# A change to a kernel

A Trainium2 kernel in Tile. Each change is traced through the code before it is run; then its result is given, and at the end why.

## The inputs

From the reference program:

~~~python
D_MODEL = 1024
BATCH = 1
SEQ = 1024
DEPTH = 1
CTX_LEN = 256
GRID_W = 64
D_MIX = D_MODEL
DN_HEAD_DIM = 128
DN_WIDTH = D_MIX // 2
DN_HEADS = DN_WIDTH // DN_HEAD_DIM
DN_CHUNK = 64
RG_WIDTH = D_MIX - DN_WIDTH
RG_BLOCKS = 8
RG_BLOCK_DIM = RG_WIDTH // RG_BLOCKS
RG_C = 8.0
CONV_K = 4
CONV_PAD_L = 2
N_GROUPS = 4
EXPERTS_PER_GROUP = 8
N_EXPERTS = N_GROUPS * EXPERTS_PER_GROUP
TOP_K = 2
D_EXPERT = D_MODEL // 4
DEEP_ALPHA = (2 * DEPTH) ** 0.25
DEEP_BETA = (8 * DEPTH) ** -0.25
LN_EPS = 1e-5
NORM_EPS = 1e-6
SPLITS = (3 * DN_WIDTH, 4 * DN_WIDTH, 4 * DN_WIDTH + 2 * DN_HEADS, 4 * DN_WIDTH + 4 * DN_HEADS,
          4 * DN_WIDTH + 4 * DN_HEADS + RG_WIDTH)
D_IN = 4 * DN_WIDTH + 4 * DN_HEADS + 2 * RG_WIDTH
kernel_name = "hybrid_deltanet_rglru_hmoe_dit"
_first_inputs = setup_inputs
_narrow_inputs = setup_inputs
~~~

The reference program's inputs, by name, type and shape:

~~~text
x: float32 [1, 1024, 1024]
c: float32 [1, 1024]
ctx: float32 [1, 256, 1024]
c_ctx: float32 [1024]
w_ada: float32 [1, 1024, 6144]
b_ada: float32 [1, 6144]
w_in: float32 [1, 1024, 3088]
conv_qkv_w: float32 [1, 4, 1536]
dn_a_log: float32 [1, 2, 4]
dn_dt_bias: float32 [1, 2, 4]
dn_onorm_w: float32 [1, 128]
rg_conv_w: float32 [1, 4, 512]
rg_conv_b: float32 [1, 512]
rg_wa: float32 [1, 2, 8, 64, 64]
rg_ba: float32 [1, 2, 512]
rg_wi: float32 [1, 2, 8, 64, 64]
rg_bi: float32 [1, 2, 512]
rg_lambda: float32 [1, 2, 512]
w_out: float32 [1, 1024, 1024]
ln_g: float32 [1, 2, 1024]
ln_b: float32 [1, 2, 1024]
router_wg: float32 [1, 1024, 4]
router_bg: float32 [1, 4]
router_we: float32 [1, 1024, 32]
router_be: float32 [1, 32]
w_e_gate: float32 [1, 32, 1024, 256]
w_e_up: float32 [1, 32, 1024, 256]
w_e_down: float32 [1, 32, 256, 1024]
~~~

## The kernel

This version passes the check below. Parts that the changes do not touch are left out, as marked.

~~~python
from contextlib import ExitStack
import numpy as np
import concourse.bass as bass
import concourse.tile as tile
from concourse import mybir
from concourse.masks import make_identity
from concourse._compat import with_exitstack
F32 = mybir.dt.float32
F32R = mybir.dt.float32r
I32 = mybir.dt.int32
AF = mybir.ActivationFunctionType
ALU = mybir.AluOpType
AX = mybir.AxisListType
PSUM = bass.MemoryType.PSUM
DRAM = bass.MemoryType.DRAM
P = 128
D = 1024
KT = D // P
NL = 1024
NC_ = 256
NT = NL + NC_
LN_EPS = 1e-5
# ... lines 23 to 27 left out
ORDER = [21, 5, 23, 11, 17, 6, 12, 0, 13, 18, 1, 7, 8, 14, 4, 19, 2, 10, 15, 3, 16, 22, 20, 9]
def plan():
    blocks, runs = [], {}
    for b, pieces in enumerate(SHAPE):
        o = 0
        blocks.append([])
        for r, n in pieces:
            blocks[-1].append((r, o, n))
# ... lines 36 to 38 left out
            else:
                run.append([b * 128 + o, n])
            o += n
    ranks = []
    for r in range(32):
        (base, s1), (base2, n2) = (runs[r] + [[runs[r][0][0] + runs[r][0][1], 0]])[:2]
        assert len(runs[r]) <= 2
        ranks.append((base, s1, base2 - s1 - base, s1 + n2))
    several = [b for b, p in enumerate(blocks) if len(p) > 1]
    assert several == list(range(several[0], len(blocks)))
    only = np.full((4, len(several), 128), 8192, dtype=np.float32)
    for j, b in enumerate(several):
        for i, (r, o, n) in enumerate(blocks[b]):
            only[i, j, o:o + n] = 0
    return blocks, ranks, several[0], np.ascontiguousarray(only.transpose(2, 0, 1).reshape(128, -1))
BLOCKS, RANKS, ONE, ONLY = plan()
NBLK = len(BLOCKS)
NF = 4
PRI = 200
HFB, HIA, LOP = 4, (0, 2, 4, 6), ()
LNA, LNP, ADAN = (3, 7), (), 9
LNV, RAWX = 0, 0
B_SQ, B_H2, B_Z, B_Y, B_HT = 2, 2, 3, 2, 1
NB = 4
XB, YH = 3, 12
WDVE, RY = (0, 1, 2, 3), 1
SQA, ORP, ZP, YLP = set(range(6, 8)), set(range(0, 8)), set(range(0, 8)), set(range(4, 8))
YB = 3
# ... lines 67 to 72 stand in the diff
         router_wg, router_bg, router_we, router_be, w_e_gate, w_e_up, w_e_down, ranks, only, out):
    nc = tc.nc
    cst = ctx.enter_context(tc.tile_pool(name="cst", bufs=1))
    cas = ExitStack()
    ca = cas.enter_context(tc.tile_pool(name="ca", bufs=1))
    psx = [None, None, 0, 0]
    def psum_phase(nm, nj):
        if psx[0]:
            psx[0].close()
        psx[0] = ExitStack()
        psx[1] = psx[0].enter_context(tc.tile_pool(name=f"ps{nm}{nj}", bufs=1, space=PSUM, reuse_waits="tile"))
        psx[2:] = nm, nj
    psum_phase(*PA['PM'])
    hps = ExitStack()
    hp = hps.enter_context(tc.tile_pool(name="hp", bufs=1, side="right"))
    early = ExitStack()
    sb = early.enter_context(tc.tile_pool(name="early", bufs=1))
# ... lines 90 to 93 left out
    little = [cst, 2]
    def small(shape, name):
        return little[0].tile(shape, F32, name=name, tag=name, bufs=little[1])
    def rsqrt(o, v, n, add=0.0, kind=""):
        p = o.shape[0]
        u = small([p, n], "rs_u" + kind)
        w = small([p, n], "rs_w" + kind)
        t = small([p, n], "rs_t" + kind)
        nc.vector.tensor_scalar(u, v, float(add), 1e-37, op0=ALU.add, op1=ALU.max)
        nc.vector.tensor_scalar(o.bitcast(I32), u.bitcast(I32), -0.5, float(0x5F1FFFF9), op0=ALU.mult, op1=ALU.add)
        nc.vector.tensor_scalar_mul(u, u, -0.5)
        nc.vector.tensor_tensor(w, o, o, op=ALU.mult)
        nc.vector.scalar_tensor_tensor(w, w, 2 * 0.703952253, u, op0=ALU.mult, op1=ALU.mult)
        nc.vector.scalar_tensor_tensor(o, w, 0.703952253 * 2.38924456, o, op0=ALU.add, op1=ALU.mult)
        nc.vector.tensor_tensor(w, o, o, op=ALU.mult)
        nc.vector.tensor_tensor(w, w, u, op=ALU.mult)
        nc.vector.tensor_scalar(t, w, 1.5, 2.5, op0=ALU.mult, op1=ALU.add)
        nc.vector.tensor_tensor(w, t, w, op=ALU.mult)
        nc.vector.scalar_tensor_tensor(o, w, 1.875, o, op0=ALU.add, op1=ALU.mult)
    half = cst.tile([P, 4], F32, name="half")
    nc.gpsimd.memset(half, -0.5)
    def rsqrt_pool(o, v, mul, add, kind=""):
        n = o.shape[1]
        u, w = small([P, n], "rp_u" + kind), small([P, n], "rp_w" + kind)
        if isinstance(add, float):
            nc.gpsimd.tensor_scalar(u, v, mul, add, op0=ALU.mult, op1=ALU.add)
        else:
            nc.gpsimd.tensor_scalar(u, v, mul, None, op0=ALU.mult)
            nc.gpsimd.tensor_tensor(u, u, add, op=ALU.add)
        nc.gpsimd.tensor_tensor(o, u, half[:, 0:n], op=ALU.pow)
        nc.gpsimd.tensor_tensor(w, o, o, op=ALU.mult)
        nc.gpsimd.tensor_tensor(w, w, u, op=ALU.mult)
        nc.gpsimd.tensor_scalar(w, w, -0.5, 1.5, op0=ALU.mult, op1=ALU.add)
        nc.gpsimd.tensor_tensor(o, o, w, op=ALU.mult)
    def paired(t, t0, n):
        if t0 < 1024:
            v = t[:, 0:NL].rearrange("p (a r c) -> p a r c", r=4, c=64)
            return [v[:, :, 0:4:3, :] if t0 == 0 else v[:, ::-1, 2:0:-1, :]]
        v = t[:, NL:NT].rearrange("p (r c) -> p r c", c=64)
        return [v[:, 0:4:3, :], v[:, 2:0:-1, :]]
    ident = cst.tile([P, P], F32, name="ident")
    make_identity(nc, ident)
    sel32 = ca.tile([P, 32], F32, name="sel32")
    nc.vector.tensor_reduce(sel32, ident.rearrange("p (g r) -> p r g", r=32), axis=AX.X, op=ALU.add)
    selb = ca.tile([P, P], F32, name="selb")
    nc.vector.tensor_copy(selb, sel32[:, 0:1].to_broadcast([P, P]))
# ... lines 140 to 143 left out
    def later(s, after):
        tc.add_manual_dep(s.ins, after.ins.name, mybir.DependencyInfo(mybir.DependencyClass.Sync, mybir.DependencyReason.SCHED_ONLY), reason="needed sooner")
# ... lines 146 to 154 left out
    def ada_rows(n):
        w = sb.tile([P, KT, 512], F32, name="wada", tag="wada", bufs=2)
        ada.append(nc.sync.dma_start(w, w_ada_v[:, :, n * 512:(n + 1) * 512]))
        if n == 0:
            for t in (8, 9):
                xt[t] = sb.tile([P, D], F32, name="xt", tag="xt", bufs=6)
# ... lines 161 to 181 left out
    for t in range(4):
        xt[t] = sb.tile([P, D], F32, name="xt", tag="xt", bufs=6)
        later(nc.scalar.dma_start(xt[t], x[0, t * P:(t + 1) * P, :]), ada[2])
    xw = sb.tile([P, 4, D], F32, name="xw", tag="wada", bufs=2)
# ... lines 186 to 188 left out
    nc.vector.tensor_tensor(modc, pmod[:, 0:32].rearrange("p (j s) -> p j s", s=2), bc_[:, 0:16, None].to_broadcast([P, 16, 2]), op=ALU.add)
# ... lines 190 to 197 left out
    for tiles in ((8, 9), (0, 1), (2, 3), (4, 5), (6, 7)):
        mv = sb.tile([P, 2, 2], F32, name="mv", tag="mv", bufs=3)
        for j in range(2):
            st = sb.tile([P, 2, 6], F32, name="st", tag="st", bufs=3)
            for q in range(2):
                nc.vector.bn_stats(st[:, q, :], xt[tiles[j]][:, q * 512:(q + 1) * 512])
            nc.vector.bn_aggr(mv[:, j, :], st)
        rs = sb.tile([P, 2], F32, name="rs", tag="rs", bufs=3)
        if tiles[0] < LNV:
            rsqrt(rs, mv[:, :, 1], 2, LN_EPS, "a")
        else:
            rsqrt_pool(rs, mv[:, :, 1], 1.0, LN_EPS, "a")
        for j in range(2):
            t = tiles[j]
            if t in LNA:
                nb = sb.tile([P, 1], F32, name="nb", tag="nb", bufs=3)
                nc.gpsimd.tensor_tensor(nb, mv[:, j, 0:1], rs[:, j:j + 1], op=ALU.mult)
                nc.gpsimd.tensor_scalar(nb, nb, -1.0, None, op0=ALU.mult)
                nc.scalar.activation(xt[t], xt[t], AF.Identity, bias=nb, scale=rs[:, j:j + 1])
            else:
                (nc.gpsimd if t in LNP else nc.vector).tensor_scalar(xt[t], xt[t], mv[:, j, 0:1], rs[:, j:j + 1], op0=ALU.subtract, op1=ALU.mult)
    for gi, (tiles, t0) in enumerate((((8, 9), 1024), ((0, 1, 2, 3), 0), ((4, 5, 6, 7), 512))):
        nt = len(tiles)
        N = nt * P
        s = 0 if t0 < 1024 else 1
        pbd = pj()
        for k in range(KT):
            pt = pm()
            for i, t in enumerate(tiles):
                nc.tensor.transpose(pt[:, i * P:(i + 1) * P], xt[t][:, k * P:(k + 1) * P], ident)
            hf = sb.tile([P, 512], F32, name="hf", tag="hf", bufs=HFB)
            nc.scalar.activation(hf[:, :N], pt[:, :N], AF.Identity, bias=modc[:, k, s:s + 1], scale=modc[:, 8 + k, s:s + 1])
            if k in HIA:
                nc.scalar.activation(hhi[gi][:, k, :], pt[:, :N], AF.Identity, bias=modc[:, k, s:s + 1], scale=modc[:, 8 + k, s:s + 1])
            else:
                nc.gpsimd.tensor_copy(hhi[gi][:, k, :], hf[:, :N])
            (nc.gpsimd if k in LOP else nc.vector).tensor_tensor(hlo[gi][:, k, :], hf[:, :N], hhi[gi][:, k, :].bitcast(F32), op=ALU.subtract)
            g = k % 4
            nc.tensor.matmul(pbd[32 * g:32 * g + 32, :N], wbd[:, k, :], hf[:, :N], start=k < 4, stop=k >= 4)
        d_ = paired(rb, t0, N)
# ... lines 238 to 256 left out
    nc.scalar.dma_start(dtb[:, 0, :], dn_dt_bias[0:1].rearrange("o d h -> o (d h)").to_broadcast([P, 8]))
    nc.scalar.dma_start(dtb[:, 1, :], dn_a_log[0:1].rearrange("o d h -> o (d h)").to_broadcast([P, 8]))
    def softplus(o, v, n):
# ... lines 260 to 263 left out
        nc.scalar.activation(y, y, AF.Exp, scale=-1.0)
# ... lines 265 to 295 left out
    nc.scalar.activation(beta, bd[:, :, 0:8], AF.Tanh, scale=0.5)
    nc.vector.tensor_scalar(beta, beta, 0.5, 0.5, op0=ALU.mult, op1=ALU.add)
    gg = ca.tile([P, 10, 8], F32, name="gg")
    nc.vector.tensor_tensor(gg, bd[:, :, 8:16], dtb[:, None, 0, :].to_broadcast([P, 10, 8]), op=ALU.add)
# ... lines 300 to 302 left out
    nc.vector.scalar_tensor_tensor(gg, gg, -1.0, ea[:, None, :].to_broadcast([P, 10, 8]), op0=ALU.mult, op1=ALU.mult)
# ... lines 304 to 310 left out
    dec = cst.tile([P, 320], F32, name="dec")
# ... lines 312 to 318 left out
    main = ExitStack()
    sb = main.enter_context(tc.tile_pool(name="main", bufs=1))
    def g5(tag, n=NT, bufs=1):
        return sb.tile([P, n], F32, name=tag, tag=tag, bufs=bufs)
    w_in_v = w_in[0].rearrange("(k p) n -> p k n", p=P)
    unit = [0]
    def split_w(src, kk, n):
        raw = wp.tile([P, kk, n], F32, name="wraw", tag="wraw", bufs=PA["WRB"])
        s = nc.sync.dma_start(raw, src)
        if len(ada) < ADAN:
            ada.append(later(s, lastx if RAWX else ada[3]))
# ... lines 330 to 334 left out
        (nc.vector if i in PA["LOV"] else nc.gpsimd).tensor_tensor(lo, raw, hi.bitcast(F32), op=ALU.subtract)
# ... lines 336 to 340 left out
    def proj_cm(col, ctx_too):
        hi, lo = split_w(w_in_v[:, :, col:col + P], KT, P)
        for gi, t0, n in ((0, 1024, 256), (1, 0, 512), (2, 512, 512))[0 if ctx_too else 1:]:
# ... lines 344 to 346 left out
            yield p[:, :n], t0, n
    def conv(yy, p, t0, w, bias):
        L = 64 if t0 < 1024 else 256
        pr = p.rearrange("p (r l) -> p r l", l=L)
        yr = yy.rearrange("p (r l) -> p r l", l=L)
        if bias is None:
            (nc.vector.tensor_scalar_mul if unit[0] in PA["C1V"] else nc.scalar.mul)(yr, pr, w(2))
        else:
            if unit[0] in PA["C1V"]:
                nc.vector.tensor_scalar(yr, pr, w(2), bias, op0=ALU.mult, op1=ALU.add)
            else:
                nc.scalar.activation(yr, pr, AF.Identity, bias=bias, scale=w(2))
# ... lines 359 to 365 left out
    def act_paired(dst, src, t0, n, func):
        d = paired(dst, t0, n)
        if t0 < 1024:
# ... lines 369 to 372 left out
    dsc = ctx.enter_context(tc.tile_pool(name="dsc", bufs=1, space=DRAM))
    OFF = dict(k=0, kt=128, v=256, u=384, q=512, p=640)
    spill = [dsc.tile([P, 8, 768], F32, name=f"sp{h}", tag=f"sp{h}") for h in range(4)]
    spillc = [dsc.tile([P, 2, 512], F32, name=f"spc{h}", tag=f"spc{h}") for h in range(4)]
    zd = dsc.tile([P, 4, NL], F32, name="zd", tag="zd")
    yd = dsc.tile([P, 4, NL], F32, name="yd", tag="yd")
    md = dsc.tile([1, 4096], F32, name="md", tag="md")
    def put(h, name, t):
        c0 = OFF[name]
        nc.sync.dma_start(spill[h][:, :, c0:c0 + P], t[:, 0:NL].rearrange("p (m c) -> p m c", c=P))
        if name not in "qp":
            nc.sync.dma_start(spillc[h][:, :, c0:c0 + P], t[:, NL:NT].rearrange("p (m c) -> p m c", c=P))
    mcol = cst.tile([P, 32], F32, name="mcol")
    rrow = cst.tile([P, 8, 4], F32, name="rrow")
    scol = cst.tile([P, 4, 3, 2, 10], F32, name="scol")
    osc = cst.tile([P, 2, 10, 4], F32, name="osc")
    nc.vector.tensor_copy(osc[0:64], ec[0:64])
    nc.vector.tensor_copy(osc[64:128], ec[64:128, ::-1])
    def col(name, n=10, bufs=2):
        return cst.tile([P, n], F32, name=name, tag=name, bufs=bufs)
# ... lines 393 to 395 left out
    done = set()
    def advance():
        for q in queues:
            if q:
                try:
                    next(q[0][1])
                except StopIteration:
                    done.add(q.pop(0)[0])
    def need(name):
        while name not in done:
            advance()
    tiles = {}
    def prep_a(h):
        kT = tiles[h, "k"]
        pss = pm()
        sq = g5("t5", bufs=2)
        nc.scalar.activation(sq, kT, AF.Square)
        for m in range(10):
            nc.tensor.matmul(pss[:, m:m + 1], sq[:, m * P:(m + 1) * P], ones, start=True, stop=True)
# ... lines 415 to 418 left out
        def tok(src, name):
            dst = g5("t5", bufs=2)
            for m0, m1 in ((0, 4), (4, 8), (8, 10)):
                pt = pm()
                for m in range(m0, m1):
                    nc.tensor.transpose(pt[:, (m - m0) * P:(m - m0 + 1) * P], src[:, m * P:(m + 1) * P], ident)
                (nc.vector.tensor_copy if (name, m0) in PA["TOK"] else nc.scalar.copy)(dst[:, m0 * P:m1 * P], pt[:, :(m1 - m0) * P])
# ... lines 426 to 428 left out
        E = [sb.tile([P, 10, 64], F32, name="e", tag="e", bufs=4) for _ in range(3)]
        for i, (mk, lm, d) in enumerate(((0, m_le, 0), (1, m_gt, 0), (2, m_lt, 1))):
            rg_ = sb.tile([P, 10, 64], F32, name="seg", tag="seg", bufs=1)
            (nc.vector if i < PA["RGV"] else nc.gpsimd).tensor_tensor(rg_, m64[:, None, mk, :].to_broadcast([P, 10, 64]),
                                    gg[:, :, 4 * d + h:4 * d + h + 1].to_broadcast([P, 10, 64]), op=ALU.mult)
# ... lines 434 to 439 left out
        rsqrt(nu, ss, 10)
# ... lines 441 to 444 left out
        for d in range(2):
            b = col(f"bn{d}")
            nc.vector.tensor_tensor(b, beta[:, :, 4 * d + h], nu, op=ALU.mult)
            bn.append(b)
            b2 = col(f"bnn{d}")
            nc.vector.tensor_tensor(b2, b, nu, op=ALU.mult)
            bn2.append(b2)
# ... lines 452 to 460 left out
        sc = lambda c: c[:, :, None].to_broadcast([P, 10, 64])
# ... lines 462 to 465 left out
        (nc.vector if 4 < PA['EMV'] else nc.gpsimd).tensor_tensor(E[1], E[1], m64[:, None, 1, :].to_broadcast([P, 10, 64]), op=ALU.mult)
        (nc.vector if 5 < PA['EMV'] else nc.gpsimd).tensor_tensor(E2, E2, m64[:, None, 2, :].to_broadcast([P, 10, 64]), op=ALU.mult)
# ... lines 468 to 470 left out
        done.add(f"V{h}")
# ... lines 472 to 477 left out
        sq = g5("t5", bufs=2)
        nc.scalar.activation(sq[:, 0:NL], qT, AF.Square)
        for m in range(8):
            nc.tensor.matmul(pss[:, 16 + m:17 + m], sq[:, m * P:(m + 1) * P], ones, start=True, stop=True)
# ... lines 482 to 486 left out
        PT = g5("PT", NL)
        PTv = PT.rearrange("p (m d c) -> p m d c", d=2, c=64)
        for m0, m1 in ((0, 4), (4, 8), (8, 10)):
            pg = pm()
            for m in range(m0, m1):
                for e in range(2):
                    c0 = m * P + e * 64
                    for w, src in enumerate((kT, qT) if m < 8 else (kT,)):
                        o = (m - m0) * P + 64 * w
                        nc.tensor.matmul(pg[64 * e:64 * e + 64, o:o + 64], kT[:, c0:c0 + 64], src[:, c0:c0 + 64], start=True, stop=True)
# ... lines 497 to 505 left out
    def prep_b(h, At, bn0, inu):
# ... lines 507 to 543 left out
        for d in range(2):
            py = pm()
# ... lines 546 to 591 left out
    def ada_late():
        for n in range(8):
# ... lines 594 to 610 left out
            c0 = 4 * n
# ... lines 612 to 631 left out
        for p, t0, n in proj_cm(2064 + j * P, True):
# ... lines 633 to 635 left out
    def rg_gates(j, xc):
# ... lines 637 to 685 left out
        for t0 in (0, 512):
            nat = lambda t: t[:, t0:t0 + 512].rearrange("p (a b c) -> p a b c", b=2, c=64)
# ... lines 688 to 693 left out
        for p, t0, n in proj_cm(2576 + j * P, False):
# ... lines 695 to 711 left out
        for p, t0, n in proj_cm(1536 + h * P, False):
# ... lines 713 to 719 left out
        for _ in w:
# ... lines 721 to 726 left out
    for _ in side:
# ... lines 728 to 733 left out
    ALPHA = 2.0 ** 0.25
    pfp = ctx.enter_context(tc.tile_pool(name="pf", bufs=1, space=PSUM, reuse_waits="tile"))
    rc = ctx.enter_context(tc.tile_pool(name="rc", bufs=1))
# ... lines 737 to 739 left out
    wo = ctx.enter_context(tc.tile_pool(name="wo", bufs=1, reuse_waits="tile"))
    fin = ExitStack()
    sb = fin.enter_context(tc.tile_pool(name="fin", bufs=1))
    def iota(name, w, pattern, base, cm, shape=None):
        i_ = rc.tile([P, w], I32, name=name + "i", tag="iotai", bufs=2)
        nc.gpsimd.iota(i_, pattern=pattern, base=base, channel_multiplier=cm)
# ... lines 746 to 781 left out
        slot = 2 - p if context else p % 3
# ... lines 783 to 787 left out
    def bcast(src, name):
        t = sb.tile([P, D], F32, name=name)
        nc.sync.dma_start(t, src.to_broadcast([P, D]))
# ... lines 791 to 794 left out
    h2d = dsc.tile([NL, D], F32, name="h2d", tag="h2d")
    acc = dsc.tile([NL, D], F32, name="acc", tag="acc")
    xd = dsc.tile([NL, D], F32, name="xd", tag="xd")
    mod2 = rc.tile([P, 2, KT], F32, name="mod2")
    w = {}
    def prepare():
        g1 = sb.tile([P, D], F32, name="g1", tag="h2", bufs=B_H2)
        nc.sync.dma_start(g1, md[:, 0:D].to_broadcast([P, D]))
        for i, k in enumerate((4, 5, 6, 7, 0, 1, 2, 3)):
            raw = sb.tile([P, D], F32, name="wor", tag="x1", bufs=XB)
            nc.sync.dma_start(raw, w_out[0, k * P:(k + 1) * P, :])
            (nc.vector if i in WDVE else nc.gpsimd).tensor_tensor(raw, raw, g1, op=ALU.mult)
            for n in range(2):
                cs = slice(n * 512, (n + 1) * 512)
                nc.scalar.copy(whi[n][:, k, :], raw[:, cs])
                nc.gpsimd.tensor_tensor(wlo[n][k // 4][:, k % 4, :], raw[:, cs], whi[n][:, k, :].bitcast(F32), op=ALU.subtract)
# ... lines 811 to 816 left out
        w["lg"] = bcast(ln_g[0, 0:1, :], "lg0")
        w["lb"] = bcast(ln_b[0, 0:1, :], "lb0")
# ... lines 819 to 823 left out
        nc.vector.tensor_copy(shb, mod2[:, 0, :, None].to_broadcast([P, KT, P]))
        yield 2
        pt = pf(2)
        for k in range(KT):
            nc.tensor.matmul(pt[:, 64:100], shb[:, k, :], w["r"][:, k, :], start=k == 0, stop=k == KT - 1)
        nc.vector.tensor_tensor(rbias, rbias, pt[:, 64:100], op=ALU.add)
        nc.vector.tensor_tensor(w["r"], w["r"], mod2[:, 1, :, None].to_broadcast([P, KT, 36]), op=ALU.mult)
    onw = cst.tile([P, 1], F32, name="onw")
# ... lines 832 to 834 left out
    def project(yh, yl, half, x1, a, sums=None):
        for n in range(2):
            cs = slice(n * 512, (n + 1) * 512)
# ... lines 838 to 842 left out
            more_ = dict(accum_out=sums[:, n:n + 1]) if sums is not None else {}
            nc.vector.scalar_tensor_tensor(x1[:, cs], x1[:, cs], a, pw, op0=ALU.mult, op1=ALU.add, **more_)
    def rest():
        for p in range(7, -1, -1):
            ts_ = slice(p * P, (p + 1) * P)
            yr = sb.tile([P, 4, P], F32, name="yr", tag="z", bufs=B_Z)
            nc.sync.dma_start(yr, yd[:, :, ts_])
            x1 = sb.tile([P, D], F32, name="x1", tag="x1", bufs=XB)
            for b in range(2):
                c0 = 64 * (p if (p + b) % 2 == 0 else 15 - p)
                nc.sync.dma_start(x1[64 * b:64 * b + 64, :], x[0, c0:c0 + 64, :])
# ... lines 854 to 856 left out
            nc.gpsimd.tensor_tensor(yl, yr, yh.bitcast(F32), op=ALU.subtract)
# ... lines 858 to 861 left out
    def finish(p):
        ts_ = slice(p * P, (p + 1) * P)
# ... lines 864 to 867 left out
        x1 = sb.tile([P, D], F32, name="x1", tag="x1", bufs=XB)
        nc.sync.dma_start(x1, xd[ts_, :])
        o = o_[p]
        sq = sb.tile([P, 4, P], F32, name="sq", tag="sq", bufs=B_SQ)
        ms, rq = small([P, 4], "ms"), small([P, 4], "rq")
        if p in SQA:
            for h in range(4):
                nc.scalar.activation(sq[:, h, :], o[:, h, :], AF.Square, accum_out=ms[:, h:h + 1])
        else:
            nc.scalar.activation(sq, o, AF.Square)
            nc.vector.tensor_reduce(ms, sq, axis=AX.X, op=ALU.add)
        rsqrt_pool(rq, ms, 1.0 / P, rrow[:, p, :], "o")
        (nc.gpsimd if p in ORP else nc.vector).tensor_tensor(o, o, rq[:, :, None].to_broadcast([P, 4, P]), op=ALU.mult)
        yield 3
        pt = pf(1)
        for h in range(4):
            nc.tensor.transpose(pt[:, h * P:(h + 1) * P], o[:, h, :], ident)
        if p in ZP:
            nc.scalar.activation(sq, pt.rearrange("p (h f) -> p h f", f=P), AF.Identity, scale=onw)
            nc.gpsimd.tensor_tensor(z, z, sq, op=ALU.mult)
        else:
            nc.vector.scalar_tensor_tensor(z, pt.rearrange("p (h f) -> p h f", f=P), onw, z, op0=ALU.mult, op1=ALU.mult)
        nc.scalar.copy(yh, z)
        (nc.gpsimd if p in YLP else nc.vector).tensor_tensor(yl, z, yh.bitcast(F32), op=ALU.subtract)
        yield 2
        sums = small([P, 3], "sums")
        yield from project(yh, yl, 0, x1, 1.0, sums)
        h2 = sb.tile([P, D], F32, name="h2", tag="h2", bufs=B_H2)
        nm = small([P, 1], "nmx")
        nc.gpsimd.tensor_scalar(nm, sums[:, 0:1], sums[:, 1:2], -1.0 / D, op0=ALU.add, op1=ALU.mult)
        rs = stds(x1, nm, h2, LN_EPS, "x")
        nc.vector.scalar_tensor_tensor(x1, x1, nm, w["lg"], op0=ALU.add, op1=ALU.mult)
        nc.vector.scalar_tensor_tensor(x1, x1, rs, w["lb"], op0=ALU.mult, op1=ALU.add, accum_out=sums[:, 2:3])
        nc.scalar.dma_start(acc[ts_, :], x1)
        yield 2
        nm = small([P, 1], "nmh")
        nc.gpsimd.tensor_scalar(nm, sums[:, 2:3], -1.0 / D, None, op0=ALU.mult)
        rs = stds(x1, nm, h2, ALPHA * ALPHA * LN_EPS, "h")
        nb = small([P, 1], "nb2")
        nc.gpsimd.tensor_tensor(nb, nm, rs, op=ALU.mult)
        nc.scalar.activation(h2, x1, AF.Identity, bias=nb, scale=rs)
# ... lines 909 to 912 left out
        for b in range(2):
            pt = pf(2)
            for k in range(4):
                nc.tensor.transpose(pt[:, k * P:(k + 1) * P], h2[:, (4 * b + k) * P:(4 * b + k + 1) * P], ident)
            nc.scalar.copy(hT[:, 4 * b:4 * b + 4, :], pt.rearrange("p (k f) -> p k f", f=P))
# ... lines 918 to 925 left out
    def stds(v, nm, t, eps, kind):
        var, rs = small([P, 1], "var" + kind), small([P, 1], "rs2" + kind)
        nc.scalar.activation(t, v, AF.Square, bias=nm, accum_out=var)
        rsqrt_pool(rs, var, 1.0 / D, eps, kind)
        return rs
    active, clock = [], [0]
    def start(g, before=0):
        active.append([g, clock[0], before])
    def tick():
        clock[0] += 1
        for a in list(active):
            if a[1] <= clock[0]:
                try:
                    with tc.high_priority(a[2]):
                        a[1] = clock[0] + (next(a[0]) or 1)
# ... lines 941 to 949 left out
    def scan_step(step):
        first, last = step == 0, step == 19
# ... lines 952 to 957 left out
        hf = [slice(64 * ((t + d) % 2), 64 * ((t + d) % 2) + 64) for d in range(2)]
        ab = t % 2
        part = lambda h, name, c0, n=64: s_[:, h, OFF[name] + c0:OFF[name] + c0 + n]
# ... lines 961 to 988 left out
        for i, hh in enumerate(pairs):
# ... lines 990 to 992 left out
            if not last:
# ... lines 994 to 999 left out
        if not last:
# ... lines 1001 to 1021 left out
    for step in range(20):
        t = step - 4
        for _ in scan_step(step):
# ... lines 1025 to 1033 left out
    psm = ctx.enter_context(tc.tile_pool(name="psm", bufs=1, space=PSUM, reuse_waits="tile"))
    rt = ctx.enter_context(tc.tile_pool(name="rt", bufs=1, side="right", reuse_waits="tile"))
    me = ctx.enter_context(tc.tile_pool(name="me", bufs=1, side="right", reuse_waits="tile"))
    more[0] = psm
    V = nc.vector
    BIG = float(1 << 20)
    def T_(shape, name, dt=F32, bufs=1):
        return rt.tile(shape, dt, name=name, tag=name, bufs=bufs)
# ... lines 1042 to 1045 left out
    load = T_([P, 32], "load")
# ... lines 1047 to 1049 left out
    permi = T_([1, 32], "permi", I32)
    ptab = psm.tile([P, 512], F32, name="ptab", tag="ptab")
    bc = lambda a, n: a[:, None, :].to_broadcast([P, n, 32])
    def first_max(v, n, nt, name):
        mx = T_([P, nt], name + "mx")
        V.tensor_reduce(mx, v, axis=AX.X, op=ALU.max)
        k = T_([P, nt, n], name + "k")
        V.tensor_tensor(k, v, mx[:, :, None].to_broadcast([P, nt, n]), op=ALU.is_ge)
        V.tensor_tensor(k, k, down8[:, None, 0:n].to_broadcast([P, nt, n]), op=ALU.mult)
        km = T_([P, nt], name + "km")
        V.tensor_reduce(km, k, axis=AX.X, op=ALU.max)
        V.tensor_tensor(k, k, km[:, :, None].to_broadcast([P, nt, n]), op=ALU.is_equal)
        return k, mx
    def choose(s0, n):
        ss = slice(s0, s0 + n)
# ... lines 1065 to 1072 left out
        for k, o in enumerate((o1_, o2_)):
            V.tensor_tensor(O[:, k, ss], og[:, :, :, None].to_broadcast([P, n, 4, 8]), o.rearrange("p (m g) e -> p m g e", g=4), op=ALU.mult)
        V.tensor_tensor(OO[:, ss], Of[:, 0, ss], Of[:, 1, ss], op=ALU.add)
        dg = T_([P, n, 4], "dg")
        V.tensor_tensor(dg, G, gmx[:, :, None].to_broadcast([P, n, 4]), op=ALU.subtract)
# ... lines 1078 to 1080 left out
        V.tensor_tensor(ex, m2_.rearrange("p (m g) -> p m g", g=4), m1_.rearrange("p (m g) -> p m g", g=4), op=ALU.subtract)
        V.tensor_tensor(ex, ex, og, op=ALU.mult)
        V.tensor_reduce(e1, ex, axis=AX.X, op=ALU.add)
# ... lines 1084 to 1086 left out
        V.tensor_reduce(pg, dg, axis=AX.X, op=ALU.add)
        V.scalar_tensor_tensor(pg, e1, 1.0, pg, op0=ALU.add, op1=ALU.mult)
# ... lines 1089 to 1091 left out
    def rank(load):
        key = T_([P, 32], "key")
        V.scalar_tensor_tensor(key, load, 32.0, iodn, op0=ALU.mult, op1=ALU.add)
# ... lines 1095 to 1097 left out
        V.tensor_reduce(kcol, kd_, axis=AX.X, op=ALU.add)
        V.tensor_scalar(kd_, key[0:32, :], kcol, None, op0=ALU.is_lt)
        pk = psm.tile([P, 512], F32, name="py", tag="py", bufs=3)
# ... lines 1101 to 1110 left out
        V.tensor_tensor(krt, rt_[:, None, :].to_broadcast([32, 4, 32]), kr[:, :, None].to_broadcast([32, 4, 32]), op=ALU.mult)
        nc.tensor.matmul(pk[:, 64:192], on128[0:32, :], krt, start=True, stop=True)
        V.tensor_copy(kv, pk[:, 64:192].rearrange("p (i e) -> p i e", e=32))
    def split(slot, n, name, s0, T_=T_, ge=None):
        ge = T_([P, 2, n, 32], name + "ge") if ge is None else ge
        sk, ski, hii = T_([P, 2, n], name + "sk"), T_([P, 2, n], name + "ski", I32), T_([P, 2, n], name + "hii", I32)
        slo, shi = T_([P, 2, n], name + "slo"), T_([P, 2, n], name + "shi")
        V.tensor_tensor(ge, slot[:, None].to_broadcast([P, 2, n, 32]), Of[:, :, s0:s0 + n], op=ALU.mult)
        V.tensor_reduce(sk, ge, axis=AX.X, op=ALU.add)
        V.tensor_copy(ski, sk)
        V.tensor_scalar(hii, ski, 7, None, op0=ALU.arith_shift_right)
        V.tensor_copy(shi, hii)
        V.tensor_scalar(ski, ski, 127, None, op0=ALU.bitwise_and)
        V.tensor_copy(slo, ski)
        return slo, shi
    def slots(s0, n):
        i = str(n)
        slot, ge = T_([P, n, 32], "slot" + i), T_([P, n, 32], "sge" + i)
# ... lines 1129 to 1132 left out
        V.tensor_tensor(slot, slot, ge, op=ALU.add)
        V.tensor_tensor(ge, p_, bc(kv[:, 3, :], n), op=ALU.is_ge)
        V.scalar_tensor_tensor(slot, ge, BIG, slot, op0=ALU.mult, op1=ALU.add)
        slo, shi = split(slot, n, "m" + i, s0)
        if not places:
            places.append(wo.tile([P, 2, 8, P], F32, name="places", tag="d4"))
        alo = places[0][:, :, s0:s0 + n, :]
        bh, bv = T_([P, 2, n, NBLK], "bh" + i), T_([P, 2, n, 2, NBLK], "bv" + i)
        V.tensor_tensor(bh, io128[:, None, None, 0:NBLK].to_broadcast([P, 2, n, NBLK]), shi[:, :, :, None].to_broadcast([P, 2, n, NBLK]), op=ALU.is_equal)
        for k in range(2):
            V.tensor_tensor(alo[:, k], io128[:, None, :].to_broadcast([P, n, P]), slo[:, k, :, None].to_broadcast([P, n, P]), op=ALU.is_equal)
        for j in range(2):
            V.tensor_tensor(bv[:, :, :, j, :], bh, valw[:, j, :, s0:s0 + n, None].to_broadcast([P, 2, n, NBLK]), op=ALU.mult)
        return alo, bv
    def table(alo, bv, n, o, start, stop):
        m = 2 * bv.shape[-1]
# ... lines 1149 to 1151 left out
    def rows_of(pt, n, name):
        ri, w = T_([P, n], name + "ri", I32), T_([P, n], name + "w")
        V.tensor_scalar(ri, pt[:, 0:n], NONE, None, op0=ALU.add)
        V.tensor_copy(w, pt[:, n:2 * n])
        return ri, w
    def before(s0, n):
# ... lines 1158 to 1161 left out
        pc = psm.tile([P, 512], F32, name="py", tag="py", bufs=3)
# ... lines 1163 to 1165 left out
    def route_first():
# ... lines 1167 to 1169 left out
        with tc.high_priority(300):
            V.tensor_copy(load, pc[:, 32 * NF:32 * NF + 32])
            yield from rank(load)
        V.tensor_copy(pos[:, 0:NF, :], pc[:, 0:32 * NF].rearrange("p (m e) -> p m e", e=32))
        ahead(-1, -1, 3)
# ... lines 1175 to 1177 left out
    def route_last():
        n = 8 - NF
        for _ in choose(NF, n):
            pass
        pc = before(NF, n)
        V.tensor_tensor(pos[:, NF:8, :], pc[:, 0:32 * n].rearrange("p (m e) -> p m e", e=32), bc(load, n), op=ALU.add)
        table(*first, NF, ptab, True, False)
        table(*slots(NF, n), n, ptab, False, True)
        V.tensor_tensor(nE, pc[:, 32 * n:32 * n + 32], load, op=ALU.add)
    sb_moe = []
    def place(tag, shape, i, last):
        pool = me if i == 0 else wo if i <= last else sb_moe[0]
        return pool.tile(shape, F32, name=f"{tag}{i}", tag=f"{tag}{i}")
    loads = []
    def behind(s, after):
        for o in ([after] if after is not None else []) + loads[-DEPTH:][:1] * (len(loads) >= DEPTH):
            tc.add_manual_dep(s.ins, o.ins.name, mybir.DependencyInfo(mybir.DependencyClass.Sync, mybir.DependencyReason.SCHED_ONLY), reason="needed sooner")
        loads.append(s)
    def load_w(e, i, after=None):
        w = place("w", [P, KT, 512], i, 2)
        sl = bass.ds(e, 1)
        behind(nc.sync.dma_start(w[:, :, 0:256], w_e_gate[0, sl].rearrange("o (k p) f -> p (o k) f", p=P)), after)
        behind(nc.sync.dma_start(w[:, :, 256:512], w_e_up[0, sl].rearrange("o (k p) f -> p (o k) f", p=P)), None)
        return w
    def load_d(e, i, after=None):
        w = place("d", [P, 2, D], i, 4)
        behind(nc.sync.dma_start(w, w_e_down[0, bass.ds(e, 1)].rearrange("o (k p) f -> p (o k) f", p=P)), after)
        return w
    uses = {}
    for i, b in enumerate(ORDER):
        for r, _, _ in BLOCKS[b]:
            uses.setdefault(r, []).append(i)
# ... lines 1210 to 1223 stand in the diff
                    ws[r] = load(regs[r], h[r], after)
    xgs = [me.tile([P, D], F32, name=f"xg{i}", tag=f"xg{i}") for i in range(2)]
    begun = False
    while active:
        if 8 - NF in through and not begun:
            begun = True
            start(route_first())
        tick()
    fin.close()
    more[0] = None
    little[:] = cst, 2
    sb = ctx.enter_context(tc.tile_pool(name="moe", bufs=1, reuse_waits="tile"))
    sb_moe.append(sb)
    ahead(-1, -1, 4)
    gt2 = sb.tile([P, D], F32, name="gt2", tag="gt2")
    nc.scalar.dma_start(gt2, md[:, 3072:4096].to_broadcast([P, D]))
    xgs.append(sb.tile([P, D], F32, name="xg2", tag="xg2"))
    for a in xgs:
        nc.gpsimd.memset(a, 0.0)
    route_last()
    ri, wslot = rows_of(ptab, NBLK, "tb")
    rows_to = T_([P, 4, NBLK - ONE], "rows_to", I32)
    V.tensor_tensor(rows_to, ptab[:, None, ONE:NBLK].to_broadcast([P, 4, NBLK - ONE]), onl, op=ALU.add)
    def parts(pieces):
        if len(pieces) == 1:
            return pieces
        k = 64 if all(o % 64 == 0 and n % 64 == 0 for _, o, n in pieces) else 32
        return [(r, i, k) for r, o, n in pieces for i in range(o, o + n, k)]
    class Block:
        def __init__(self, b, pieces, cols, to, weights):
            self.xg, self.pieces, self.cols, self.to, self.weights = xgs[b % 3], pieces, cols, to, weights
            self.used = max(o + n for _, o, n in pieces)
        def gather(self):
            return nc.gpsimd.indirect_dma_start(out=self.xg, out_offset=None, in_=h2d, in_offset=bass.IndirectOffsetOnAxis(ap=self.cols, axis=0),
                                         bounds_check=NL - 1, oob_is_err=False)
        def transpose(self):
            u = self.used
            self.xT = sb.tile([P, KT, P], F32, name="xT", tag="xT", bufs=2)
            for q in range(2):
                pt = pf()
                for k in range(4):
                    nc.tensor.transpose(pt[:, k * P:k * P + u], self.xg[0:u, (4 * q + k) * P:(4 * q + k + 1) * P], ident[0:u, 0:u])
                for k in range(4):
                    i = 4 * q + k
                    if k < 2:
                        nc.scalar.activation(self.xT[:, i, 0:u], pt[:, k * P:k * P + u], AF.Identity, bias=mod2[:, 0, i:i + 1], scale=mod2[:, 1, i:i + 1])
                    else:
                        nc.vector.tensor_scalar(self.xT[:, i, 0:u], pt[:, k * P:k * P + u], mod2[:, 1, i:i + 1], mod2[:, 0, i:i + 1], op0=ALU.mult, op1=ALU.add)
        def up(self, ws):
            u = self.used
            pu = psm.tile([P, 512], F32, name="pu", tag="pu", bufs=2)
            for k in range(KT):
                for r, o, n in parts(self.pieces):
                    nc.tensor.matmul(pu[o:o + n, :], self.xT[:, k, o:o + n], ws[r][:, k, :], start=k == 0, stop=k == KT - 1)
            self.hid = sb.tile([P, 256], F32, name="hid", tag="hid", bufs=2)
            nc.scalar.activation(self.hid[0:u], pu[0:u, 0:256], AF.Silu)
            nc.vector.tensor_tensor(self.hid[0:u], self.hid[0:u], pu[0:u, 256:512], op=ALU.mult)
        def turn(self):
            u = self.used
            pt = pf()
            for f in range(2):
                nc.tensor.transpose(pt[:, f * P:f * P + u], self.hid[0:u, f * P:(f + 1) * P], ident[0:u, 0:u])
            self.hT = sb.tile([P, 2, P], F32, name="hT", tag="hT", bufs=2)
            nc.scalar.copy(self.hT[:, :, 0:u], pt[:, 0:256].rearrange("p (f t) -> p f t", t=P)[:, :, 0:u])
        def down(self, ws):
            u = self.used
            y = sb.tile([P, D], F32, name="y", tag="y", bufs=YB)
            for q in range(2):
                qs = slice(q * 512, (q + 1) * 512)
                py = psm.tile([P, 512], F32, name="py", tag="py", bufs=3)
                for f in range(2):
# ... lines 1295 to 1303 stand in the diff
            b = ORDER[i]
            to = [rows_to[:, j, b - ONE:b - ONE + 1] for j in range(4)] if b >= ONE else [ri[:, b:b + 1]]
            blocks.append(Block(i, BLOCKS[b], ri[:, b:b + 1], to, wslot[:, b:b + 1]))
            blocks[i].got = blocks[i].gather()
    for i in range(3):
# ... lines 1309 to 1328 stand in the diff
    V.tensor_scalar(ov, ov, 0.0, 127.0, op0=ALU.max, op1=ALU.add)
    V.tensor_copy(ovi, ov)
    V.tensor_scalar(ovi, ovi, 7, None, op0=ALU.arith_shift_right)
    V.tensor_copy(ov, ovi)
    V.tensor_tensor_scan(oin, on128[:, 0:32], ov, 0.0, op0=ALU.mult, op1=ALU.add)
    novi = O_([1, 1], "novi", I32)
    V.tensor_copy(novi, oin[0:1, 31:32])
    V.tensor_tensor(ov, oin, ov, op=ALU.subtract)
    V.tensor_scalar(ov, ov, 128.0, 128.0 * NBLK, op0=ALU.mult, op1=ALU.add)
    V.tensor_tensor(ov, ov, kv[:, 3, :], op=ALU.subtract)
    osp = sb.tile([P, 4, 8, 32], F32, name="osp", tag="xg2")
    oslot, oge = osp[:, 0], osp[:, 1]
    V.tensor_tensor(oge, pos, bc(kv[:, 3, :], 8), op=ALU.is_lt)
    V.tensor_tensor(oslot, pos, bc(ov, 8), op=ALU.add)
    V.scalar_tensor_tensor(oslot, oge, BIG, oslot, op0=ALU.mult, op1=ALU.add)
    oslo, oshi = split(oslot, 8, "ov", 0, O_, osp[:, 2:4])
    nov = nc.values_load(novi[0:1, 0:1], min_val=0, max_val=48)
    jb = O_([P, 1], "jb")
    V.memset(jb, 0.0)
    with tc.For_i(0, nov, 1):
        jn = O_([P, 1], "jn")
        V.tensor_scalar_add(jn, jb, float(NBLK))
        bv = O_([P, 2, 8, 2], "obv")
        V.tensor_scalar(oge[:, 0:2, 0:8], oshi, jn, None, op0=ALU.is_equal)
        for i in range(2):
            V.tensor_tensor(bv[:, :, :, i], oge[:, 0:2, 0:8], valw[:, i], op=ALU.mult)
        pt = psm.tile([P, 512], F32, name="ptab", tag="ptab")
        for k in range(2):
            alo = sb.tile([P, 8, P], F32, name="xT", tag="xT", bufs=2)
            V.tensor_tensor(alo, io128[:, None, :].to_broadcast([P, 8, P]), oslo[:, k, :, None].to_broadcast([P, 8, P]), op=ALU.is_equal)
            for s in range(8):
                nc.tensor.matmul(pt[:, 0:2], alo[:, s, :], bv[:, k, s, :], start=k == s == 0, stop=k == 1 and s == 7)
        ori, ow = rows_of(pt, 1, "ob")
        le = O_([1, 32], "le")
        V.tensor_scalar(le, oin[0:1, :], jb[0:1, :], None, op0=ALU.is_le)
        ef = O_([1, 1], "ef")
        V.tensor_reduce(ef, le, axis=AX.X, op=ALU.add)
        ei = O_([1, 1], "ei", I32)
        V.tensor_copy(ei, ef)
        V.tensor_scalar_add(jb, jb, 1.0)
        e = nc.sync.value_load(ei[0:1, 0:1], min_val=0, max_val=31)
        one = Block(0, [(0, 0, P)], ori, [ori], ow)
        one.gather()
        one.transpose()
# ... lines 1373 to 1423 stand in the diff
_CONSTS = {'ranks': np.array(RANKS, dtype=np.float32), 'only': ONLY}
_OUTS = [((1, 1024, 1024), 'float32')]
def kernel(**inputs):
    import concourse.bacc as _bacc
    import concourse.tile as _tile
    from concourse import mybir as _mybir
    from concourse.bass_utils import run_bass_kernel_spmd as _run
    nc = _bacc.Bacc("TRN2", target_bir_lowering=False, num_devices=1)
    arrays, args = {}, []
    for name in _INS + list(_CONSTS):
        a = np.ascontiguousarray(_CONSTS[name] if name in _CONSTS else inputs[name])
        arrays[f"in_{name}_dram"] = a
        args.append(nc.dram_tensor(f"in_{name}_dram", a.shape, _mybir.dt.from_np(a.dtype), kind="ExternalInput").ap())
    for i, (shape, dtype) in enumerate(_OUTS):
        dt = _mybir.dt.from_np(np.dtype(dtype))
        args.append(nc.dram_tensor(f"out_{i}_dram", shape, dt, kind="ExternalOutput").ap())
    with _tile.TileContext(nc, schedule_with_timeline_sim=True) as tc:
# ... lines 1441 to 1444 left out
~~~

## The check

Each version is built for the chip and then run in the instruction-level simulator with its race detector on. The run must end, and the outputs must be finite and agree with the reference within bounds. A version can fail by a data race, a semaphore race, a deadlock, NaN or inf, wrong values, a read of memory that it has not written, or a refusal by the build. The simulator fills memory that was never written with NaN and refuses most reads of bytes that still belong to an earlier tile. Tile gives a tile its slot at its first write; tiles of one tag take their slots in the order in which the code first writes them, while other ready work may be reordered; a deadlock over slots is found when the kernel is built. The race detector takes semaphore waits and drains, with what follows from them, as order. Queue order serves between TensorE's matmuls and transposes, except in the row-tile case below; on another engine it does not order a compute instruction's write after an earlier compute instruction's read, whatever the distance. It also counts as data races, when nothing orders them, two engines on one PSUM bank and 32-partition quadrant, reads included; two matmuls from different row tiles of one tiling mode into one bank and quadrant; and two Pool instructions in which different Q7 cores both read or both write the same 16 partitions, the cores being counted from each operand's start partition. A wait on an engine's compute instruction covers its earlier compute instructions. Most reads of SBUF or PSUM bytes last written under another tensor's name are refused, padding included.

## Change 1, to the kernel above

~~~diff
--- before.py
+++ after.py
@@ -67,6 +67,7 @@
 DEPTH = 2
 PA = {'ORD': 'x0 z1 x1 g0 z2 z0 x2 x3 g1 g2 g3 z3', 'ZB': 'qvsa', 'ADV1': 1, 'ADV2': 2, 'PER': 1, 'A0': 0, 'SQB': 1, 'GELU': 0, 'GSTG': 1, 'PM': (4, 4), 'HIV': (3, 8, 10, 14, 17, 20, 23), 'LOV': (2, 4, 21), 'C1V': (0, 1, 3, 4, 5, 14, 15, 19, 23), 'PSS': 0, 'TOK': (('kt', 4), ('v', 4)), 'EMV': 0, 'RGV': 0, 'CVB': 3, 'WRB': 3, 'HO': 'kvq', 'SQP': 0, 'YMA': 0}
 RING = 6, 5
+LATE = 4
 @with_exitstack
 def hybrid_block(ctx, tc, x, c, ctx_in, c_ctx, w_ada, b_ada, w_in, conv_qkv_w, dn_a_log, dn_dt_bias, dn_onorm_w,
          rg_conv_w, rg_conv_b, rg_wa, rg_ba, rg_wi, rg_bi, rg_lambda, w_out, ln_g, ln_b,
@@ -1210,14 +1211,14 @@
     regs, W, Wd = {}, {}, {}
     free = [list(range(n)) for n in RING]
     held = [{}, {}]
-    def ahead(done, done_d, most=32, after=None):
+    def ahead(done, done_d, most=32, after=None, keep=(0, 0)):
         for h, f, k in zip(held, free, (done, done_d)):
             for r in sorted(h, key=lambda r: uses[r][-1]):
                 if uses[r][-1] <= k:
                     f.append(h.pop(r))
         for r in list(uses)[:most]:
-            for ws, h, f, load, last in ((W, held[0], free[0], load_w, 2), (Wd, held[1], free[1], load_d, 4)):
-                if r not in ws and f and (sb_moe or f[0] <= last):
+            for ws, h, f, load, last, k in ((W, held[0], free[0], load_w, 2, keep[0]), (Wd, held[1], free[1], load_d, 4, keep[1])):
+                if r not in ws and len(f) > k and (sb_moe or f[0] <= last):
                     if r not in regs:
                         regs[r] = nc.sync.value_load(permi[0:1, r:r + 1], min_val=0, max_val=31)
                     h[r] = f.pop(0)
@@ -1295,9 +1296,71 @@
                     for r, o, n in parts(self.pieces):
                         nc.tensor.matmul(py[o:o + n, :], self.hT[:, f, o:o + n], ws[r][:, f, qs], start=f == 0, stop=f == 1)
                 nc.vector.scalar_tensor_tensor(y[0:u, qs], py[0:u, :], self.weights[0:u], gt2[0:u, qs], op0=ALU.mult, op1=ALU.mult)
+            self.y = y
+        def add(self):
             for (r, o, n), to in zip(self.pieces, self.to):
-                nc.gpsimd.indirect_dma_start(out=acc, out_offset=bass.IndirectOffsetOnAxis(ap=to[0:o + n], axis=0), in_=y[0:o + n], in_offset=None,
+                nc.gpsimd.indirect_dma_start(out=acc, out_offset=bass.IndirectOffsetOnAxis(ap=to[0:o + n], axis=0), in_=self.y[0:o + n], in_offset=None,
                                              bounds_check=NL - 1, oob_is_err=False, compute_op=ALU.add)
+        def sums(self, x):
+            nc.gpsimd.indirect_dma_start(out=x, out_offset=None, in_=acc, in_offset=bass.IndirectOffsetOnAxis(ap=self.cols, axis=0),
+                                         bounds_check=NL - 1, oob_is_err=False)
+            self.x = x
+        def give(self, to):
+            nc.gpsimd.indirect_dma_start(out=out[0], out_offset=bass.IndirectOffsetOnAxis(ap=to, axis=0), in_=self.x, in_offset=None,
+                                         bounds_check=NL - 1, oob_is_err=False)
+    def natural(r, n, name):
+        q, i_ = O_([P, n], name + "q", I32), O_([P, n], name + "i", I32)
+        pf_, of_, nf_ = O_([P, n], name + "p"), O_([P, n], name + "o"), O_([P, n], name + "n")
+        V.tensor_scalar(q, r, 7, None, op0=ALU.arith_shift_right)
+        V.tensor_copy(pf_, q)
+        V.tensor_scalar(i_, r, 6, None, op0=ALU.arith_shift_right)
+        V.tensor_tensor(q, q, i_, op=ALU.add)
+        V.tensor_scalar(q, q, 1, None, op0=ALU.bitwise_and)
+        V.tensor_copy(of_, q)
+        V.tensor_scalar(i_, r, 63, None, op0=ALU.bitwise_and)
+        V.tensor_copy(nf_, i_)
+        V.scalar_tensor_tensor(nf_, pf_, 64.0, nf_, op0=ALU.mult, op1=ALU.add)
+        V.tensor_scalar(pf_, pf_, -128.0, 960.0, op0=ALU.mult, op1=ALU.add)
+        V.tensor_tensor(pf_, pf_, of_, op=ALU.mult)
+        V.tensor_tensor(nf_, nf_, pf_, op=ALU.add)
+        to = O_([P, n], name + "to", I32)
+        V.tensor_copy(to, nf_)
+        return to
+    norm = {}
+    def norm_rows(x, s=None):
+        v, nm, rs = small([P, 2], "v3"), small([P, 1], "nm3"), small([P, 1], "rs3")
+        if s is None:
+            s = small([P, 2], "s3")
+            for q in range(2):
+                nc.scalar.activation(norm["junk"], x[:, q * 512:(q + 1) * 512], AF.Identity, accum_out=s[:, q:q + 1])
+        nc.gpsimd.tensor_scalar(nm, s[:, 0:1], s[:, 1:2], -1.0 / D, op0=ALU.add, op1=ALU.mult)
+        for q in range(2):
+            nc.scalar.activation(norm["junk"], x[:, q * 512:(q + 1) * 512], AF.Square, bias=nm, accum_out=v[:, q:q + 1])
+        nc.gpsimd.tensor_tensor(v[:, 0:1], v[:, 0:1], v[:, 1:2], op=ALU.add)
+        rsqrt_pool(rs, v[:, 0:1], 1.0 / D, LN_EPS, "3")
+        nc.vector.scalar_tensor_tensor(x, x, nm, norm["g"], op0=ALU.add, op1=ALU.mult)
+        nc.vector.scalar_tensor_tensor(x, x, rs, norm["b"], op0=ALU.mult, op1=ALU.add)
+    def all_rows():
+        gb = place("d", [P, 2, D], free[1].pop(0), 4)
+        norm["g"], norm["b"] = gb[:, 0, :], gb[:, 1, :]
+        norm["junk"] = psm.tile([P, 512], F32, name="junk", tag="ptab")
+        nc.sync.dma_start(norm["g"], ln_g[0, 1:2, :].to_broadcast([P, D]))
+        nc.sync.dma_start(norm["b"], ln_b[0, 1:2, :].to_broadcast([P, D]))
+        xs = []
+        for i in range(2):
+            x4 = place("w", [P, 4, D], free[0].pop(0), 2)
+            xs += [x4[:, q, :] for q in range(4)]
+        for t in range(8):
+            nc.sync.dma_start(xs[t], acc[t * P:(t + 1) * P, :])
+        yield
+        for t in range(8):
+            norm_rows(xs[t])
+            for b in range(2):
+                c0 = 64 * (t if (t + b) % 2 == 0 else 15 - t)
+                nc.sync.dma_start(out[0, c0:c0 + 64, :], xs[t][64 * b:64 * b + 64, :])
+            yield
+    def O_(shape, name, dt=F32):
+        return sb.tile(shape, dt, name=name, tag=name)
     blocks = []
     def make(i):
         if i < NBLK:
@@ -1309,20 +1372,44 @@
         make(i)
     ahead(-1, -1, after=blocks[2].got)
     blocks[0].transpose()
+    L0 = NBLK - LATE
+    first_late = sb.tile([P, D], F32, name="xa", tag="xa")
+    nc.gpsimd.memset(first_late, 0.0)
+    main = all_rows()
     for i in range(NBLK + 1):
+        keep = (0, 0) if i < L0 - 2 or i > L0 else (2, 1)
         if i < NBLK:
             blocks[i].up(W)
-            ahead(i, i - 2)
+            ahead(i, i - 2, keep=keep)
+        if i == NBLK:
+            blocks[-1].sums(blocks[-1].xg)
         if i > 0:
             blocks[i - 1].down(Wd)
-            ahead(min(i, NBLK - 1), i - 1)
+            blocks[i - 1].add()
+            ahead(min(i, NBLK - 1), i - 1, keep=keep)
         if i + 1 < NBLK:
             blocks[i + 1].transpose()
             make(i + 3)
         if i < NBLK:
             blocks[i].turn()
-    def O_(shape, name, dt=F32):
-        return sb.tile(shape, dt, name=name, tag=name)
+        if i == 4:
+            out_rows = natural(ri, NBLK, "nat")
+        if i >= L0:
+            for _ in range(1 if i == L0 else 3):
+                next(main, None)
+        if L0 + 2 <= i < NBLK + 1:
+            n = i - 2
+            blocks[n].sums(first_late if n == L0 else blocks[n].xg)
+            norm_rows(blocks[n].x)
+            blocks[n].give(out_rows[:, ORDER[n]:ORDER[n] + 1])
+        if i == NBLK:
+            e_ = blocks[-1]
+            s2_ = small([P, 2], "s3")
+            for q in range(2):
+                qs = slice(q * 512, (q + 1) * 512)
+                nc.vector.scalar_tensor_tensor(e_.x[:, qs], e_.y[:, qs], 1.0, e_.x[:, qs], op0=ALU.mult, op1=ALU.add, accum_out=s2_[:, q:q + 1])
+            norm_rows(e_.x, s2_)
+            e_.give(out_rows[:, ORDER[-1]:ORDER[-1] + 1])
     ov, oin = O_([P, 32], "ov"), O_([P, 32], "oin")
     ovi = O_([P, 32], "ovi", I32)
     V.tensor_tensor(ov, nE, kv[:, 3, :], op=ALU.subtract)
@@ -1373,51 +1460,10 @@
         one.up([load_w(e, 0)])
         one.turn()
         one.down([load_d(e, 0)])
-    gb = place("w", [P, 2, D], 1, 2)
-    lg1, lb1 = gb[:, 0, :], gb[:, 1, :]
-    nc.sync.dma_start(lg1, ln_g[0, 1:2, :].to_broadcast([P, D]))
-    nc.sync.dma_start(lb1, ln_b[0, 1:2, :].to_broadcast([P, D]))
-    xs = []
-    for i in range(4):
-        x2 = place("d", [P, 2, D], 1 + i, 4)
-        for q in range(2):
-            t = 2 * i + q
-            xs.append(x2[:, q, :])
-            nc.sync.dma_start(xs[t], acc[t * P:(t + 1) * P, :])
-    mv = cst.tile([P, 8, 2], F32, name="mv3")
-    rs = cst.tile([P, 8], F32, name="rs3")
-    for t0 in range(0, 8, 2):
-        ts, two = (t0, t0 + 1), slice(t0, t0 + 2)
-        for t in ts:
-            x_, mean, var = xs[t], mv[:, t, 0:1], mv[:, t, 1:2]
-            if t in (3, 5, 6, 7):
-                sq = sb.tile([P, D], F32, name="sq2", tag="y", bufs=YB)
-                nm = small([P, 1], "nm3")
-                nc.scalar.activation(sq, x_, AF.Identity, scale=-1.0 / D, accum_out=nm)
-                nc.scalar.activation(sq, x_, AF.Square, bias=nm, accum_out=var)
-                nc.vector.tensor_scalar_mul(var, var, 1.0 / D)
-                nc.vector.tensor_scalar_mul(mean, nm, -1.0)
-            else:
-                st_ = small([P, 2, 6], "st2")
-                for q in range(2):
-                    nc.vector.bn_stats(st_[:, q, :], x_[:, q * 512:(q + 1) * 512])
-                nc.vector.bn_aggr(mv[:, t, :], st_)
-        for t in ts:
-            nc.vector.scalar_tensor_tensor(xs[t], xs[t], mv[:, t, 0:1], lg1, op0=ALU.subtract, op1=ALU.mult)
-        if t0 < 6:
-            rsqrt_pool(rs[:, two], mv[:, two, 1], 1.0, LN_EPS)
-        else:
-            rsqrt(rs[:, two], mv[:, two, 1], 2, LN_EPS)
-        for t in ts:
-            x_ = xs[t]
-            if t in (1, 2, 3):
-                nc.scalar.activation(x_, x_, AF.Identity, scale=rs[:, t:t + 1])
-                nc.gpsimd.tensor_tensor(x_, x_, lb1, op=ALU.add)
-            else:
-                nc.vector.scalar_tensor_tensor(x_, x_, rs[:, t:t + 1], lb1, op0=ALU.mult, op1=ALU.add)
-            for b in range(2):
-                c0 = 64 * (t if (t + b) % 2 == 0 else 15 - t)
-                nc.sync.dma_start(out[0, c0:c0 + 64, :], x_[64 * b:64 * b + 64, :])
+        one.add()
+        one.sums(xgs[1])
+        norm_rows(one.x)
+        one.give(natural(ori, 1, "on"))
 _INS = ['x', 'c', 'ctx', 'c_ctx', 'w_ada', 'b_ada', 'w_in', 'conv_qkv_w', 'dn_a_log', 'dn_dt_bias', 'dn_onorm_w',
         'rg_conv_w', 'rg_conv_b', 'rg_wa', 'rg_ba', 'rg_wi', 'rg_bi', 'rg_lambda', 'w_out', 'ln_g', 'ln_b',
         'router_wg', 'router_bg', 'router_we', 'router_be', 'w_e_gate', 'w_e_up', 'w_e_down']
~~~

### Trace

1. The hunks, in order.
 - `LATE = 4` is a new constant.
 - `ahead` gains `keep`. It holds back slots of the `w` ring (6) and the `d` ring (5).
 - `down` stores `self.y`, and the scatter into `acc` moves to `add`. `sums` gathers `acc` rows into an `[P, D]` tile. `give` scatters `self.x` to `out[0]`.
 - `natural` does integer arithmetic on `[P, n]`. `norm_rows` uses small tiles, `norm["junk"]`, `norm["g"]` and `norm["b"]`.
 - `all_rows` takes one `d` slot, two `w` slots and a PSUM tile `junk` with tag `ptab`. `O_` moves earlier.
 - The block loop gains `first_late` (tag `xa`, 4 KiB), the `main` generator, and late sums and gives.
 - The overflow loop gains `one.add()`, `one.sums(xgs[1])`, `norm_rows(one.x)` and `one.give(...)`. The old tail normalisation is removed.

2. `natural`: which output row does acc row r = 128p + 64b + m need? The old tail used `c0 = 64 * (t if (t + b) % 2 == 0 else 15 - t)`. The new code forms `q = (r>>7) + (r>>6)`, which is p + 2p + b, so bit 0 is (p + b) & 1. Then nf = 64p + m, plus (960 - 128p) when odd, which gives 64(15 - p) + m. That agrees. For an unused slot, whose index is large, 960 - 128p goes negative when odd, so could `give` land on a real row? The value of `NONE` is in a left-out line, so this stays open.

3. Gather buffers. `ORDER` has 24 entries, so NBLK = 24 and L0 = 20. At i = 20, `make(23)` gathers into `xgs[23 % 3]` = `xgs[2]`, which is also block 20's buffer. Would block 20's sums overwrite block 23's rows? No: `first_late if n == L0` sends block 20 elsewhere. Blocks 21 and 22 use `xgs[0]` and `xgs[1]`, and no block 24 or 25 exists. Block 23 reuses `xgs[2]` at i = 24, after its transpose at i = 22. `nc.gpsimd.memset(first_late, 0.0)` and the memset of `xgs` cover the rows that the bounds check skips. This closes.

4. The last block. `blocks[-1].sums` is coded before `blocks[23].add()`, so x holds the sums through block 22, and `e_.y` is added on the Vector engine. Both operands are in SBUF and both start at partition 0, which is legal. The full-height read of `e_.y` needs `used` = 128 for `BLOCKS[9]`. `SHAPE` is left out, so this is not decided.

5. The order of writes to `out`. `all_rows` yields once after its loads and once per tile.
 - i = 20: one `next`, which issues the loads of `acc` after `blocks[19].add()`.
 - i = 21: t = 0, 1, 2.
 - i = 22: t = 3, 4, 5. After that, block 20's `give` is coded.
 - i = 23: t = 6, 7, then the end. After that, block 21's `give`.

 Are all the general rows written before the first late give? No. Seven `next` calls have run by the give at i = 22, and nine are needed. Tiles 6 and 7 were loaded before block 20's add, yet they are written to `out` after block 20's give. Any block-20 token in acc rows 768 to 1023 that no later block carries then loses that expert's part. If the two writes are ordered as coded, the values are wrong. If nothing orders them, they race. This is a real fault, visible only at run time.

6. Ring slots. At i = 18 to 20, `keep` is (2, 1), and the pops in `all_rows` at i = 20 take from `free`. Whether enough slots are free, and which index `gb` gets, depends on `SHAPE`. If `gb` were index 0, `load_d(e, 0)` in the overflow loop would ask for the same tag `d0` while `norm["g"]` is still used later. The index cannot be derived from the printed lines.

7. PSUM tag `ptab`. The pool is `psm = ... bufs=1`, so the tag has one slot. Its tiles, in order of first write:
 - (a) The outer `ptab`. Its last readers are `rows_of(ptab, NBLK, "tb")` and `rows_to`, both before the block loop.
 - (b) `norm["junk"] = psm.tile([P, 512], F32, name="junk", tag="ptab")`, first written at i = 21 by `nc.scalar.activation(norm["junk"], ...)`.
 - (c) In the overflow loop, `pt = psm.tile([P, 512], F32, name="ptab", tag="ptab")`, first written by the matmuls into `pt[:, 0:2]`.

 From (a) to (b) is fine, since (a) is finished by then.

8. From (b) to (c): is `junk` finished when `pt` wants the slot? The accesses of `junk` are all the `norm_rows` calls. The last of them is the new `norm_rows(one.x)` inside `tc.For_i`, coded after `pt`. With `s` None it writes `junk` twice through Identity and twice through Square. The release of a tile waits for all its accessors, so `junk` keeps the single slot at least until that call is done.

9. Can that call run without `pt`? It reads `one.x`, filled by `one.sums(xgs[1])`, whose index is `self.cols` = `ori`. That comes from `ori, ow = rows_of(pt, 1, "ob")`, which reads `pt`. So the matmul into `pt` waits for the release of `junk`, the release waits for the activations in `norm_rows(one.x)`, those wait for the gather, the gather needs `ori`, and `ori` needs `pt`. The cycle closes.

10. Can something break it? `norm["junk"]` is set once, in `all_rows`, and is never replaced by a new tile for the loop. `pt` passes no `bufs`, and the pool has `bufs=1`. A trip count `nov` of 0 does not help, because the body is traced and scheduled whatever its run-time count. Reordering does not help either, because each edge is a slot or data dependence.

11. Was the cycle there before? In the old code, the only earlier `ptab` tile was (a), with no access inside or after the loop, and the old tail used tag `y` tiles as scratch. Both the second tile and its late access come from this change.

12. Other tags met in the loop. `osp` has tag `xg2`, and the last use of `xgs[2]` is the give at i = 24, before it. `alo` and `one.xT` share `xT` with two slots and no late use of an older tile. `xgs[1]` has no successor under `xg1`. The `w` tiles of `all_rows` end at i = 23. None of these makes a second certain cycle.

13. Weighing. Two faults stand. The general rows for t = 6, 7 written after block 20's give would corrupt rows, but only in a run. The one-slot `ptab` tag, with `junk` used after `pt` has been asked for, is certain on every schedule and is met while slots are assigned at build. The forecast is a deadlock over the `ptab` slot, found by the build.

Verdict before the run: it deadlocks (chance of passing: 4 in 100).

### Result

The version deadlocked.

~~~text
DeadlockException: Deadlock detected!
Tile ptab_10105 (needed by I-10108, InstMatmult from kernel.py::1447) is waiting for a slot of tag 'ptab' (without tag= or offset=, a tile's tag is its name) of pool 'psm' (bufs=1); all of that tag's slots are held by junk_9548.
If the tiles on a line above must be live at the same time, raise bufs= for their tag or give some of them another tag.
  line 1486, in kernel: with _tile.TileContext(nc, schedule_with_timeline_sim=True) as tc:
~~~

## Trying a fix

Steps 7 to 9: `ptab_10105` is the loop's `pt`, and `junk_9548` holds `ptab` at least until `norm_rows(one.x)`. The loop needs its own `junk` after `pt`. Step 5 found a second fault: seven of nine `next` calls precede block 20's `give`; four per step supply nine.

~~~diff
--- before.py
+++ after.py
@@ -1396,5 +1396,5 @@
             out_rows = natural(ri, NBLK, "nat")
         if i >= L0:
-            for _ in range(1 if i == L0 else 3):
+            for _ in range(1 if i == L0 else 4):
                 next(main, None)
         if L0 + 2 <= i < NBLK + 1:
@@ -1463,4 +1463,5 @@
         one.add()
         one.sums(xgs[1])
+        norm["junk"] = psm.tile([P, 512], F32, name="junk", tag="ptab")
         norm_rows(one.x)
         one.give(natural(ori, 1, "on"))
~~~

The outer `junk` now ends at i = 24, so `pt` can take the slot; `rows_of` ends `pt`, and the loop's `junk` follows. No PSUM bank is added. All eight general tiles are written before block 20's `give`. Two risks remain: `gb` may sit at index 0, where `load_d(e, 0)` would wait for it, although the message names only `ptab`, and the last block may use fewer than 128 rows. Chance of passing: 76 in 100.

The patched version passed the check.

The run confirms that both hunks together pass, with no new deadlock behind the first; nothing ran on a chip. The loop's own `junk` cures the fault for the check and gives up nothing of the change. The step from 3 to 4 packs the eight general tiles into i = 21 and 22. The code bears out the order that step 5 found; whether the check's inputs meet that fault is not shown. Both risks in the forecast rested on left-out lines.

## Why change 1 failed

The deciding rule is that a slot is given at first write and freed only after all accessors of its tile. The first half is a stated rule of the check; the second follows from how Tile generates releases. Before the change the loop's `pt` line was safe, because the only other printed `ptab` tile was last read before the block loop.

For the order of writes to `out`, the rule is that a later-coded write to the same rows stands last, so a general row loaded from `acc` before the `add` of a block that carries it has to be written before the last `give` of that row. Whether the check's inputs hold a row that breaks without this is not shown.

On a chip. The build stops while the instructions are being ordered, so no program exists and nothing reaches a chip.

The trace in hindsight. The cause matches: steps 7 to 9 decided it. The order of the writes to `out` in step 5 also follows from the code: 1 + 3 + 3 = 7 `next` calls precede block 20's `give`, against 9 needed, and tiles 6 and 7 are loaded before block 20's `add`. Its harm needs a block-20 token in acc rows 768 to 1023 that no later block carries, and nothing printed shows that the check's inputs have one, so step 13's "would corrupt rows" is unproven for them. The failing version stopped at the build, so it computed no values, and the patched version changed that order. Its pass also settles, for the check's inputs, the doubts left on `NONE` (step 2), `BLOCKS[9]` (step 4) and free slots with the index of `gb` (step 6), all resting on left-out lines.

To carry over. When a scratch tile takes the tag of a one-slot pool and a helper using it is then called later, in a loop body too, list every tile first written under that tag and check that no access of the old tile has to run after the new tile's first write, directly or through other instructions, and, where the new tile is first written in a loop, that an old tile written before the loop is not used inside it.
